# A change to a kernel

A Trainium2 kernel in raw Bass. Each change is traced through the code before it is run; then its result is given, and at the end why.

## The inputs

From the reference program:

~~~python
D_MODEL = 1024
BATCH = 1
SEQ = 256
DEPTH = 1
DEC_BATCH = 1
DEC_SEQ = 1024
PAST_LEN = 256
GRID_W = 64
EPS = 1e-6
D_FOURIER = 256
N_FOURIER_GROUPS = 4
D_FOURIER_GROUP = D_FOURIER // N_FOURIER_GROUPS
D_CONV = 256
CONV_WIDTH = 31
D_MLSTM = 512
N_HEADS_M = 4
HEAD_DIM_M = D_MLSTM // N_HEADS_M
N_DIRS = 2
CHUNK = 128
N_GATES = 2 * N_DIRS * N_HEADS_M
D_MIX = D_FOURIER + D_CONV + D_MLSTM
D_IN_PROJ = D_FOURIER + 2 * D_CONV + 4 * D_MLSTM + N_GATES
N_EXPERTS = 16
N_EXPERT_GROUPS = 4
EXPERTS_PER_GROUP = N_EXPERTS // N_EXPERT_GROUPS
TOP_K = 2
D_EXPERT = 256
N_MOD = 6
kernel_name = 'hybrid_fnet_conformer_mlstm_moe_diffusion_step'
~~~

The reference program's inputs, by name, type and shape:

~~~text
x_prompt: float32 [1, 256, 1024]
x_sample: float32 [1, 1024, 1024]
state_C: float32 [1, 1, 2, 4, 128, 128]
state_n: float32 [1, 1, 2, 4, 128]
state_m: float32 [1, 1, 2, 4]
c: float32 [1, 1024]
c_ctx: float32 [1024]
w_ada: float32 [1, 1024, 6144]
b_ada: float32 [1, 6144]
norm1_g: float32 [1, 1024]
norm2_g: float32 [1, 1024]
w_in: float32 [1, 1024, 2832]
w_fnet: float32 [1, 256, 256]
w_dw: float32 [1, 31, 256]
b_dw: float32 [1, 256]
conv_ln_g: float32 [1, 256]
conv_ln_b: float32 [1, 256]
w_pw: float32 [1, 256, 256]
b_gate: float32 [1, 16]
g_mh: float32 [1, 512]
w_out: float32 [1, 1024, 1024]
w_router: float32 [1024, 16]
b_router: float32 [16]
w_exp_gate: float32 [1, 16, 1024, 256]
w_exp_up: float32 [1, 16, 1024, 256]
w_exp_down: float32 [1, 16, 256, 1024]
final_g: float32 [1024]
~~~

## The kernel

This version passes the check below. Parts that the changes do not touch are left out, as marked.

~~~python
import numpy as np
import concourse.bass as bass
from concourse import mybir
from contextlib import ExitStack
F32 = mybir.dt.float32
F32R = mybir.dt.float32r
I32 = mybir.dt.int32
BF16 = mybir.dt.bfloat16
U32 = mybir.dt.uint32
ALU = mybir.AluOpType
ACT = mybir.ActivationFunctionType
AX = mybir.AxisListType
P = 128
D = 1024
KD = D // P
TP, TS = 256, 1024
T = TP + TS
NT = T // P
PT_TILES = TP // P
HT = T // 2
HTILES = NT // 2
GW = HT // 2
NH, HD = 4, 128
NE, NGRP, EPG = 16, 4, 4
FE = 256
# ... lines 26 to 28 left out
NCH = 23
XA, CA, GT, QQ, KK, OO = 0, 2, 4, 6, 10, 14
NSLOT = 18
NADA = 48
ADA_FIRST = 16
ROWG = 36
NBLK = 36
SK = 3
WARM = 3
HK = 4
MORE = 4
# ... lines 40 to 46 stand in the diff
NROWS1 = C_WDW + 2 * TAPS
def program(nc, a, o):
# ... lines 49 to 62 left out
    RA = sbuf("RA", [P, 8 * T])
    RS = sbuf("RS", [P, 4 * D])
    with nc.sbuf_tensor("slot_parts", [P, NSLOT * T], F32R) as slot_parts:
        aTl = slot_parts[:, 19 * D:19 * D + 2 * FE].rearrange("p (b j t) -> p b j t", b=2, j=2)
    RB = sbuf("RB", [P, NSLOT * T])
# ... lines 68 to 74 left out
    RC = sbuf("RC", [P, NT * NH * (HD + 1)])
# ... lines 76 to 78 left out
    RW = sbuf("RW", [P, 4 * D])
    RE = sbuf("RE", [P, 3 * T])
# ... lines 81 to 92 left out
    gvec = sbuf("gvec", [ROWG, 3])
# ... lines 94 to 110 left out
    def xtile(t):
        h, i = divmod(t, HTILES)
        base = (h * NSLOT + (10 if h == 0 else 0)) * HT + i * D
        return RB[:, base:base + D]
    def xntile(t):
        h, i = divmod(t, HTILES)
# ... lines 117 to 126 stand in the diff
    poscol = RB[:, posb + 512:posb + 1024]
    SPAN0 = HT - TP
    HEAD = SPAN0 - PAD
    va = HTILES * NH * (HD + 1)
    uhead = RC[:, va:va + 2 * (PAD + SPAN0)].rearrange("p (j t) -> p j t", j=2)
    ub = (NSLOT + OO) * HT
    urest = RB[:, ub:ub + 2 * (3 * PAD + HT)].rearrange("p (j t) -> p j t", j=2)
    psum = ctx.enter_context(nc.psum_tensor("psum", [P, 8, 512], F32))
# ... lines 135 to 189 left out
    def wout(k):
        reg = RS if k < 4 else RC
# ... lines 192 to 195 left out
    rb = (NSLOT + 10) * HT
    ga1 = RB[:, rb:rb + 2 * D].rearrange("p (s c) -> p s c", s=2)
    ga2 = RB[:, rb + 2 * D:rb + 4 * D].rearrange("p (s c) -> p s c", s=2)
    fg = RB[:, rb + 4 * D:rb + 5 * D]
    NX = 2
# ... lines 201 to 208 stand in the diff
    NTAB = 37 + NE + NE + P
# ... lines 210 to 217 left out
    idxS = maskb[:, 0:NBLK].bitcast(U32)
    idxsc = sbuf("idxsc", [P, 2, 1], U32)
    wslot, ofprompt = maskf[:, 0:NBLK], maskf[:, NBLK:2 * NBLK]
    idxU = maskb[:, NBLK:2 * NBLK + 1].bitcast(U32)
    idxc = sbuf("idxc", [P, 2, 1], U32)
    eidI = sbuf("eidI", [P, NBLK], I32)
    offI = sbuf("offI", [P, NBLK], I32)
    endI = sbuf("endI", [P, NE], I32)
# ... lines 226 to 232 stand in the diff
    xT = RW[:, 2 * D:4 * D].rearrange("p (b k t) -> p b k t", b=2, k=KD)
    mb = 3 * WE
    act_g = RB[:, mb:mb + 2 * FE].rearrange("p (b f) -> p b f", b=2)
    act_a = RB[:, mb + 2 * FE:mb + 4 * FE].rearrange("p (b f) -> p b f", b=2)
    assert mb + 4 * FE <= 19 * D and 19 * D + 2 * FE <= rb + 2 * D
    G_U = SK * 2 * FE
    D_U = KD * 2 * FE
    SPLIT0 = 2 * NCH + HK + NT - 1 + 2 + NT - MORE
# ... lines 241 to 264 left out
    lg_ps = sem("lg_ps")
    lpart_ps = sem("lpart_ps")
# ... lines 267 to 271 left out
    tok_ps = sem("tok_ps")
    route_ok = sem("route_ok")
    w_full = sem("w_full")
# ... lines 275 to 288 left out
    idxs_ok = sem("idxs_ok")
# ... lines 290 to 297 left out
    pos_in = sem("pos_in")
# ... lines 299 to 301 left out
    cols_ps = sem("cols_ps")
# ... lines 303 to 305 left out
    ada_used = sem("ada_used")
    pos_rows = sem("pos_rows")
    mod_ok = sem("mod_ok")
# ... lines 309 to 394 left out
        last = n == NU - 1
# ... lines 396 to 399 left out
    xs_dram = nc.dram_tensor("xs_scratch", (TS, D), F32, kind="Internal").ap()
# ... lines 401 to 403 left out
    VBANK = ((4, 5, 6, 7, 0), (4, 5, 6, 7, 2))
# ... lines 405 to 415 left out
    GBANK = (0, 1, 2, 3)
# ... lines 417 to 423 left out
    def scratch(n, r=0):
        reg = (RE, RS, RC)[r]
# ... lines 426 to 431 left out
    wsum, eidf, blk0, third = scratch(NT), scratch(NBLK), scratch(NBLK), scratch(NBLK)
    BATCH = NT - 3
# ... lines 434 to 464 left out
    def _(sp):
        for t in range(HTILES):
            src = a["x_prompt"][t * P:(t + 1) * P] if t < PT_TILES else a["x_sample"][(t - PT_TILES) * P:(t - PT_TILES + 1) * P]
            sp.dma_start(xtile(t), src).then_inc(x_in[t], 16)
# ... lines 469 to 473 left out
        for h in range(2):
            n0 = h * NCH
            def load_proj(n, r, c, free):
                sp.wait_ge(wlo_ok, free)
                src = a["w_in"][c] if isinstance(c, int) else a["w_in"][bass.ds(c, 1)].rearrange("a p k n -> (a p) k n")
                sp.dma_start(raw[:, r], src).then_inc(raw_full[r], 16)
            def load_ada(i, r, used):
                sp.wait_ge(ada_used, used)
                src = a["w_ada"][bass.ds(i, 1)].rearrange("a p k n -> (a p) k n")
# ... lines 483 to 489 stand in the diff
                load_proj(n0, n0 % 2, 0, n0 - 1)
                first = 1
# ... lines 492 to 498 stand in the diff
                        row = (t - PT_TILES) * (P // GRID_W) + g
# ... lines 500 to 531 left out
        sp.wait_ge(ada_used, NADA)
        sp.dma_start(RA[0:2, fa:fa + Q4 + 1 + P + 1], a["ctsx"]).then_inc(raw_full[1], 16)
# ... lines 534 to 541 left out
        for q in range(2):
            for n, p0 in ((ROWS64, 64), (ROWS96, 96)):
                src = a["b_ada64"] if p0 == 64 else a["b_ada96"]
                sp.dma_start(RA[p0 + q:p0 + q + 1, bada0:bada0 + n], src.rearrange("(a n) -> a n", a=1)).then_inc(pos_in, 16)
# ... lines 546 to 551 left out
        sp.dma_start(wr[:, :, :], a["w_router"]).then_inc(tab_in, 16)
# ... lines 553 to 582 left out
        def load_x(t):
            src = a["x_prompt"][t * P:(t + 1) * P] if t < PT_TILES else xs_dram[(t - PT_TILES) * P:(t - PT_TILES + 1) * P]
            sp.dma_start(xr[:, t % NX], src).then_inc(x_in[t], 16)
        def store_h2(t):
# ... lines 587 to 592 stand in the diff
            if t + NX < NT:
                sp.wait_ge(x1_ok, 2 * (t + 1))
# ... lines 595 to 618 stand in the diff
            e = sp.value_load(listI[0:1, n], min_val=0, max_val=NE - 1)
            return a["w_exp"][bass.ds(e, 1)].rearrange("a p n -> (a p) n")
        load_expert(2, listed(slice(2, 3)), 16 * WPART * 2)
        with sp.Fori(1, NE // 3) as i:
            for r in range(3):
                done = sp.value_load(endI[0:1, bass.ds(i * 3 + (r - 3), 1)], min_val=1, max_val=NBLK)
                src = listed(bass.ds(i * 3 + r, 1))
                sp.wait_ge(w_full, i * (48 * WPART) + 16 * WPART * r)
                sp.wait_ge(gu_ps, done)
                sp.wait_ge(wlo_ok, done * 3 + SPLIT0)
                load_expert(r, src, None)
        done = sp.value_load(endI[0:1, NE - 4:NE - 3], min_val=1, max_val=NBLK)
        src = listed(slice(NE - 1, NE))
        sp.wait_ge(gu_ps, done)
        sp.wait_ge(wlo_ok, done * 3 + SPLIT0)
# ... lines 634 to 640 stand in the diff
        sp.wait_ge(onehot, 4 + LATE)
        sp.wait_ge(added, pairs * 32 + 16 * (3 - LATE))
# ... lines 643 to 651 left out
    def _(gp):
        nc.gpsimd.memset(ident[:, :], 0.0).then_inc(ident_ok, 1)
        gp.wait_ge(ident_ok, 1)
        gp.affine_select(out=ident[:, :], in_=ident[:, :], compare_op=ALU.not_equal, fill=1.0, base=0,
                         pattern=[[-1, P]], channel_multiplier=1).then_inc(ident_ok, 1)
        nc.gpsimd.memset(mhalf[:, :], -0.5).then_inc(ident_ok, 1)
        nc.gpsimd.memset(ones1[:, :], 1.0).then_inc(ident_ok, 1)
        nc.gpsimd.memset(RC[:, 4 * D:5 * D], 0.0).then_inc(ident_ok, 1)
# ... lines 660 to 663 left out
        gp.wait_ge(const_ok, 3)
        gp.affine_select(out=maskf[:, :], in_=maskf[:, :], compare_op=ALU.is_ge, fill=NEG, base=0,
                         pattern=[[1, P]], channel_multiplier=-1).then_inc(const_ok, 1)
        gp.affine_select(out=maskb[:, :], in_=maskb[:, :], compare_op=ALU.is_ge, fill=NEG, base=0,
                         pattern=[[-1, P]], channel_multiplier=1).then_inc(const_ok, 1)
        gp.wait_ge(ident_ok, 4)
        for t in range(NT):
            gp.wait_ge(ss_ok, t + 1)
            nc.gpsimd.tensor_scalar(ss[:, 1, t:t + 1], ss[:, 0, t:t + 1], 1.0 / D, EPS, ALU.mult, ALU.add)\
                .then_inc(rstd_ok, 1)
            gp.wait_ge(rstd_ok, 2 * t + 1)
# ... lines 675 to 679 left out
        def head_rms(q):
            t = DONE[q][1]
            gp.wait_ge(hsq_ok, NH * (q + 1))
            nc.gpsimd.tensor_scalar(hss[:, 1, t], hss[:, 0, t], 1.0 / HD, EPS, ALU.mult, ALU.add).then_inc(hrs_ok, 1)
            gp.wait_ge(hrs_ok, 2 * q + 1)
            nc.gpsimd.tensor_tensor(hss[:, 2, t], hss[:, 1, t], mhalf[:, 0:NH], ALU.pow).then_inc(hrs_ok, 1)
        gp.wait_ge(ada_ev, KD + NADA - ADA_FIRST)
        gp.wait_ge(pos_in, 48 + 64)
        gp.wait_ge(cen_ok, 4)
        for p0, n in ((64, ROWS64), (96, ROWS96)):
            rows = RE[p0:p0 + 2, 0:n]
            nc.gpsimd.tensor_tensor(rows, rows, RA[p0:p0 + 2, bada0:bada0 + n], ALU.add).then_inc(mrow_ok, 1)
        gp.wait_ge(mrow_ok, 2)
        gp.wait_ge(zero_out, 16)
        nc.gpsimd.memset(vaug[:, :, :, HD], 1.0).then_inc(ones_ok, 1)
        gp.wait_ge(gtr_ps, 4)
        gp.wait_ge(mrow_out, 48)
        nc.gpsimd.memset(Cst[:, 0:2], 0.0).then_inc(ones_ok, 1)
        for n, (c, d, t) in enumerate(UNITS):
            gp.wait_ge(den_ok, 3 * (n + 1))
            if n == 0:
                gp.wait_ge(fn_ok, JOINED)
            nc.gpsimd.tensor_tensor(Hd[:, d, t].rearrange("p (h e) -> p h e", h=NH), numb[:, :, 0:HD],
                                    dens[:, 2, :].unsqueeze(2).broadcast_to([P, NH, HD]), ALU.mult).then_inc(h_ok, 1)
            for q in due(n, 0):
                gp.wait_ge(h_ok, n + 1)
# ... lines 706 to 708 left out
        gp.wait_ge(var_ps, 2)
        nc.gpsimd.memset(onesd[:, :], 1.0).then_inc(const_ok, 1)
        gp.wait_ge(conv, 2 * TAPS)
        nc.gpsimd.memset(upper, 1.0).then_inc(tab_ok, 1)
        gp.wait_ge(tab_ok, 1)
        gp.affine_select(out=upper, in_=upper, compare_op=ALU.is_ge, fill=0.0, base=-1,
                         pattern=[[1, P]], channel_multiplier=-1).then_inc(tab_ok, 1)
        def root(n, col):
            gp.wait_ge(ss_ok, n)
            nc.gpsimd.tensor_scalar(ss[:, 1, col:col + 1], ss[:, 0, col:col + 1], 1.0 / D, EPS, ALU.mult, ALU.add).then_inc(rstd_ok, 1)
            gp.wait_ge(rstd_ok, 2 * n - 1)
# ... lines 720 to 725 left out
        gp.wait_ge(route_ok, 2)
        for b in range(2):
            gp.wait_ge(h2_out[b], STORED)
        for r in range(2):
            nc.gpsimd.tensor_copy(idxc[:, r], idxU[:, r:r + 1]).then_inc(idx_ok, 1)
        for r in range(2):
            gp.wait_ge(idx_ok, r + 1)
            fetch(r)
        gp.wait_ge(xg_full[0], 16)
        nc.gpsimd.tensor_copy(idxc[:, 0], idxU[:, 2:3]).then_inc(idx_ok, 1)
        def add_rows(r, n, following):
            gp.wait_ge(yb_ok, n + 2)
            if not isinstance(n, int) or n > 0:
                gp.wait_ge(added, n * 16)
            gp.wait_ge(idxs_ok, n + 1)
# ... lines 741 to 749 stand in the diff
            gp.wait_ge(xg_full[1 - j], i * 16 + 16 * (j + 1))
            col = i * 2 + (3 + j)
            nc.gpsimd.tensor_copy(idxc[:, 1 - j], idxU[:, col:col + 1] if isinstance(col, int) else idxU[:, bass.ds(col, 1)])\
              .then_inc(idx_ok, 1)
# ... lines 754 to 759 stand in the diff
        with gp.Fori(0, pairs) as i:
# ... lines 761 to 763 left out
        for j in range(3 - LATE):
            add_rows(j % 2, pairs * 2 + (2 + j), bass.ds(pairs * 2 + (3 + j), 1))
        for t in range(NT):
            root(2 * NT + t + 1, t)
# ... lines 768 to 774 stand in the diff
                return
            for b in range(2):
                act.wait_ge(h2tr_ps, NT + b)
                nc.scalar.activation(cols[:, b], psum[:, 4 + b, :], ACT.Copy).then_inc(h2T_ok, 1)
        def logits_part(t):
            act.wait_ge(lpart_ps, t + 1)
            nc.scalar.activation(part[t % 2][:, :], psum[:, 6 if t < BATCH else 7, 256:256 + P], ACT.Copy).then_inc(lpart_ok, 1)
# ... lines 782 to 793 left out
        act.dma_start(rows1[:, :], a["rows1"]).then_inc(rows_in, 16)
# ... lines 795 to 801 stand in the diff
            act.dma_start(xs_dram[p0:p0 + P, :], xtile(t)).then_inc(xs_out, 16)
# ... lines 803 to 808 left out
        def first_rows(k):
            act.wait_ge(ada_used, 2 * (k + 1))
            rows = row1[:, 2 * k * P:2 * (k + 1) * P]
            nc.scalar.activation(rows, psum[:, 2 + k % 2, 0:2 * P], ACT.Copy).then_inc(ada_ev, 1)
# ... lines 813 to 818 left out
        def ada_part(j, used):
            act.wait_ge(ada_used, used)
# ... lines 821 to 824 left out
        def evac_half(h):
# ... lines 826 to 834 stand in the diff
                    act.wait_ge(hT_ok, 2 * (g - 1))
                for b, (c0, c1) in enumerate(((0, TP), (TP, HT))):
# ... lines 837 to 839 left out
        def evac_chunk(n1, bank, dst):
            act.wait_ge(cm_ps, n1)
            nc.scalar.activation(dst, psum[:, bank:bank + 2, 0:GW], ACT.Copy).then_inc(cm_ev, 1)
# ... lines 843 to 854 left out
        for h in range(2):
            n0 = h * NCH
            evac_half(h)
            if h == 0:
# ... lines 859 to 862 left out
                act.dma_start(acc_dram[T:T + P], RC[:, 4 * D:5 * D]).then_inc(zero_out, 16)
# ... lines 864 to 866 left out
            if h == 0:
                act.wait_ge(pos_in, 48)
            bank = 2 * (n0 % 2)
            cols = slice(h * HT, (h + 1) * HT)
            nc.scalar.activation(LI[:, cols].rearrange("p (g t) -> p g t", g=2), psum[0:ROWG, bank:bank + 2, 0:GW],
                                 ACT.Identity, bias=gvec[:, 0:1]).then_inc(gates_ev, 1)
            nc.scalar.activation(LF[:, cols].rearrange("p (g t) -> p g t", g=2),
                                 psum[64:64 + ROWG, bank:bank + 2, 0:GW], ACT.Copy).then_inc(cm_ev, 1)
# ... lines 875 to 900 left out
            nc.scalar.activation(PT[:, h, GT:GT + 2], PT[:, h, GT:GT + 2], ACT.Sigmoid).then_inc(gt_sig, 1)
            if h == 0:
                act.wait_ge(xs_out, 16 * (HTILES - PT_TILES))
# ... lines 904 to 921 left out
            for i in range(HTILES):
                if i < HTILES - 1:
                    act.wait_ge(vtok_ps, h * (HTILES - 1) + i + 1)
# ... lines 925 to 951 left out
        def gate_columns(q):
            act.wait_ge(gtr_ps, q + 1)
            src = psum[:, GBANK[q], 0:NT * ROWG].rearrange("p (t r) -> p t r", r=ROWG)
# ... lines 955 to 1033 left out
        def mix_high(t):
            h, cols = tile_cols(t)
            act.wait_ge(half_ps, t if t <= MORE else t + 1)
            nc.scalar.activation(mixp[:, 0], PT[:, h, 0:HK, cols], ACT.Copy).then_inc(whi_ok, 1)
        def heads_high(t):
            h, cols = tile_cols(t)
            if t == MORE:
                act.wait_ge(mod_ok, 2 * KD + 2)
# ... lines 1042 to 1045 left out
            nc.scalar.activation(headp[:, t % 2, 0], PT[:, h, QQ:QQ + 2, cols], ACT.Copy).then_inc(whi_ok, 1)
# ... lines 1047 to 1052 left out
        for t in range(NT):
# ... lines 1054 to 1057 left out
            if t == BATCH:
                act.wait_ge(lg_ps, BATCH)
                nc.scalar.activation(score[:, 0:BATCH * NE], psum[:, 6, 0:BATCH * NE], ACT.Sigmoid).then_inc(sig_ok, 1)
# ... lines 1061 to 1064 left out
            h2_transposed(t)
            logits_part(t)
# ... lines 1067 to 1073 stand in the diff
            nc.scalar.activation(xT[:, r, SK:KD].rearrange("p k t -> p (k t)"), xbanks[:, SK * P:D], ACT.Copy)
            nc.scalar.activation(xTh[:, r].rearrange("p k t -> p (k t)"), xbanks[:, 0:SK * P], ACT.Copy).then_inc(xt_ok, 1)
# ... lines 1076 to 1078 left out
        def gate_high(r, blk, read):
            need = act.value_load(eidI[0:1, blk], min_val=16 * WPART, max_val=16 * WPART * NE)
            off = act.value_load(offI[0:1, blk], min_val=0, max_val=2 * WE)
            act.wait_ge(w_full, need)
            if read is not None:
                act.wait_ge(gu_ps, read)
            nc.scalar.activation(esplit[:, r, 0, 0:G_U], wexp[:, bass.ds(off, G_U)], ACT.Copy).then_inc(whi_ok, 1)
        def down_high(r, blk, read):
            need = act.value_load(eidI[0:1, blk], min_val=16 * WPART, max_val=16 * WPART * NE)
            off = act.value_load(offI[0:1, blk], min_val=0, max_val=2 * WE)
            act.wait_ge(w_full, need)
# ... lines 1090 to 1094 left out
        def gate_silu(r, n):
            act.wait_ge(gu_ps, n)
            nc.scalar.activation(act_g[:, r], psum[:, r, 0:FE], ACT.Silu).then_inc(sg_ok, 1)
        act.wait_ge(o_ps, O_ALL)
        for b in range(2):
            act.wait_ge(h2_out[b], STORED)
# ... lines 1101 to 1108 stand in the diff
            for j in range(2):
                r = 1 - j
                a_high(j, i * 2 + (1 + j))
                x_chan(j, i * 2 + (3 + j))
# ... lines 1113 to 1127 left out
            row_high(b, n + (4 + b - LATE))
        for t in range(NT):
# ... lines 1130 to 1136 stand in the diff
        def ada(out, r):
            for k in range(KD):
                q = 32 * (k % 4)
                last = nc.tensor.matmul(out(q), silc[:, k, :], raw[:, r, k], start=(k < 4), stop=(k >= 4))
            last.then_inc(ada_used, 1)
        def positions(s0, s1):
            for s in range(s0, s1):
                nc.tensor.matmul(psum[:, 4 + s], possel[:, s, :], postab[:, :], start=True, stop=True)\
                    .then_inc(posr_ps, 1)
        def first_ada(k, filler=0):
            if k >= 2:
                pe.wait_ge(ada_ev, k - 1)
            pe.wait_ge(ada_in[k], 32)
            for kind in range(2):
                for c in range(KD):
                    g = 32 * (c % 4)
                    last = nc.tensor.matmul(psum[g:g + 2, 2 + k % 2, kind * P:(kind + 1) * P], silc[:, c, :], ada_raw(2 * k + kind)[:, c],
                                            start=(c < 4), stop=(c >= 4))
                last.then_inc(ada_used, 1)
                warm(filler)
        def mod_columns(k):
            pe.wait_ge(ada_ev, k + 1)
            for q in (2 * k, 2 * k + 1):
# ... lines 1160 to 1169 stand in the diff
        for h in range(2):
            n0 = h * NCH
            def input_transposes(k):
                g = h * KD + k
                if k == 0:
                    pe.wait_ge(xn_ok, HTILES * (h + 1))
                    pe.wait_ge(x_pos, 2 * (HTILES - PT_TILES)) if h == 0 else pe.wait_ge(v_ok, HTILES)
                if k == 1 and h == 1:
                    pe.wait_ge(part_ok, 14)
                    if h == 1:
                        pe.wait_ge(ada_ev, KD + 13)
                if k >= 2:
                    pe.wait_ge(f_ok, 2 * (g - 1))
                for i in range(HTILES):
                    bank, col = (4, i) if i < 2 else (5, i - 2)
                    last = nc.tensor.transpose(psum[:, 2 * (k % 2) + bank, col * P:(col + 1) * P],
                                               xntile(h * HTILES + i)[:, k * P:(k + 1) * P], ident[:, :])
                last.then_inc(tr_ps, 1)
# ... lines 1188 to 1195 left out
            def chunk(r, split, ev):
                pe.wait_ge(wlo_ok, split)
# ... lines 1198 to 1202 left out
            def first_block(k):
                pe.wait_ge(hT_ok, 2 * (KD * h + k + 1))
                last = block(n0 % 2, k)
# ... lines 1206 to 1220 stand in the diff
                pe.wait_ge(wlo_ok, n0 + 1)
                pe.wait_ge(cm_ev, evacuated(n0 - 1))
                for k in range(KD):
                    if k + 2 < KD:
                        input_transposes(k + 2)
# ... lines 1226 to 1243 left out
            def v_piece(c):
# ... lines 1245 to 1247 left out
                for i in range(HTILES):
                    bank = VBANK[h][i]
# ... lines 1250 to 1264 left out
            with pe.Fori(0, 2) as i:
                for j in range(2):
                    n = n0 + O0 + j
                    if j == 1:
                        pe.wait_ge(v_ok, HTILES * (h + 1))
                    chunk(n % 2, i * 2 + (n + 1), i * 2 + evacuated(n0 + V0 - 1 + j))
                    if h == 1:
                        if j == 0:
                            pe.wait_ge(v_ok, 2 * HTILES)
                        ada_slot(j, i * 16 + 16 * (14 + 1), i * 2 + (28 + j), i * 2 + (28 + j + KD - 1))
        pe.wait_ge(part_ok, NADA - ADA_FIRST)
        nc.tensor.matmul(psum[0:2, 7, P:2 * P], gsel, part[1][:, :], start=True, stop=True).then_inc(asum_ps, 1)
        def mm(out, lhsT, rhs, start=True, stop=True, **kw_):
            return nc.tensor.matmul(out, lhsT, rhs, start=start, stop=stop, **kw_)
        pe.wait_ge(v_ok, 2 * HTILES)
        pe.wait_ge(ada_ev, KD + NADA - ADA_FIRST)
# ... lines 1281 to 1360 left out
        pe.wait_ge(raw_full[2], 16 * ((NADA - ADA_FIRST) // 2 + 1))
# ... lines 1362 to 1368 left out
        def scores(n):
            c, d, t = UNITS[n]
            h, cols = tile_cols(t)
# ... lines 1372 to 1383 left out
        for n, (c, d, t) in enumerate(UNITS):
            h, cols = tile_cols(t)
# ... lines 1386 to 1427 left out
        def part_logits(t):
            pe.wait_ge(h2T_ok, t + 1)
            if t == BATCH:
                pe.wait_ge(mix_ok, NH * NT)
            for k in range(KD):
# ... lines 1433 to 1439 stand in the diff
            mm(psum[:, 6 if t < BATCH else 7, t * NE:(t + 1) * NE], part[t % 2][:, :], gsum4[:, :]).then_inc(lg_ps, 1)
# ... lines 1441 to 1447 left out
        for t in range(NT):
            h, cols = tile_cols(t)
            if t >= 2:
                pe.wait_ge(x1_ok, 2 * t - 3)
            for g, k in [(g, k) for g in range(2) for k in range(KD)] if t == NT - 1 else [(None, k) for k in range(KD)]:
# ... lines 1453 to 1461 left out
                if k == 2 and g == 0:
# ... lines 1463 to 1465 left out
                    positions_of(0, BATCH, psum[:, 6, 0:BATCH * NE]).then_inc(pos_ps, 1)
# ... lines 1467 to 1505 left out
        mm(psum[:, 1, 0:NE], onesd[:, :], total).then_inc(pos_ps, 1)
        def per_slot(rhs, bank, n, ready):
            pe.wait_ge(onehot, ready)
            for q in range(N2):
                last = mm(psum[:, bank, 0:n * NBLK], offhot(q), rhs[:, q], q == 0, q == N2 - 1)
            last.then_inc(tok_ps, 1)
        pe.wait_ge(x1_ok, X1_ALL)
# ... lines 1513 to 1520 stand in the diff
                pe.wait_ge(xt_ok, read)
                pe.wait_ge(xl_ok, read)
# ... lines 1523 to 1535 stand in the diff
                for xp, v in ((xTh, 0), (xTl, 0), (xTh, 1)):
                    last = mm(psum[:, r, :], xp[:, r, k], esplit[:, r, v, k * 2 * FE:(k + 1) * 2 * FE], False,
                              k == SK - 1 and v == 1)
            last.then_inc(gu_ps, 1)
            return off
# ... lines 1541 to 1545 left out
        def down(r, n, split, bank=2):
# ... lines 1547 to 1550 left out
            pe.wait_ge(wlo_ok, split)
            for g in range(2):
                for j in range(2):
                    c = G_U + j * D + g * 512
                    for ap, v in ((aTh, 0), (aTl, 0), (aTh, 1)):
                        last = mm(psum[:, bank + g, :], ap[:, r, j], esplit[:, r, v, c:c + 512], j == 0 and ap is aTh and v == 0,
# ... lines 1557 to 1565 stand in the diff
                x_trans(j, i * 16 + 32, i * 2 + (2 + j))
                gate_up(1 - j, bass.ds(i * 2 + (1 + j), 1), i * 2 + (2 + j), i * 6 + (SPLIT0 + 4 + 3 * j))
                down(j, i * 2 + (1 + j), i * 6 + (SPLIT0 + 3 + 3 * j))
        a_trans(0, pairs * 2 + 1)
        down(0, pairs * 2 + 1, pairs * 6 + (SPLIT0 + 3), 0)
# ... lines 1571 to 1581 left out
        pe.wait_ge(xt_ok, pairs * 2 + 2)
# ... lines 1583 to 1601 left out
    def _(dve):
        nc.vector.memset(psum[:, 2:4, :], 0.0).then_inc(wcol_ok, 1)
        dve.wait_ge(ident_ok, 2)
        nc.vector.tensor_reduce(gsum4[:, :], ident[:, :].rearrange("p (j q) -> p q j", j=4)[:, 0:NE, :], AX.X, ALU.add).then_inc(wcol_ok, 1)
# ... lines 1606 to 1612 stand in the diff
            dve.wait_ge(x_in[t], 32 if t == NT - 1 else 16)
            if t < HTILES:
# ... lines 1615 to 1618 left out
            else:
                dve.wait_ge(pos_rows, 16 * (NT - HTILES) * (P // GRID_W))
# ... lines 1621 to 1629 left out
        def modulation(k):
            dve.wait_ge(cols_ps, k + 2)
            kinds = slice(k, ADA_FIRST, KD)
            cols = psum[:, 2 + k % 2, 2 * P + 4 * k:2 * P + 4 * k + 4].rearrange("p (m s) -> p s m", s=2)
            nc.vector.tensor_tensor(mod[:, :, kinds], cols, bada[:, kinds].unsqueeze(1).broadcast_to([P, 2, 2]), ALU.add).then_inc(mod_ok, 1)
            dve.wait_ge(mod_ok, 2 * k + 1)
            g1 = colv[:, C_G1 + k:C_G1 + k + 1].unsqueeze(1).broadcast_to([P, 2, 1])
            nc.vector.scalar_tensor_tensor(sc1[:, :, k:k + 1], mod[:, :, KD + k:KD + k + 1], 1.0, g1, ALU.add, ALU.mult).then_inc(mod_ok, 1)
# ... lines 1638 to 1674 left out
        fw, bk = slice(0, NH), slice(32, 32 + NH)
        mprev, mlast, decs, deco = (small[:, i, :] for i in range(4))
        ch = lambda ap: ap.rearrange("p (c t) -> p c t", t=P)
        per = lambda ap, r, c0, c1: ap[r, c0 // P:c1 // P].unsqueeze(2).broadcast_to([NH, (c1 - c0) // P, P])
# ... lines 1679 to 1684 stand in the diff
            link(nc.vector.tensor_copy(rowE[fw, :], LI[fw, :]))
            link(nc.vector.tensor_scalar(rowD[fw, :], LF[fw, :], gvec[fw, 1:2], None, ALU.add))
# ... lines 1687 to 1735 left out
        def mix_tile(t):
            h, cols = tile_cols(t)
# ... lines 1738 to 1906 left out
        def mix_low(t):
            h, cols = tile_cols(t)
            dve.wait_ge(whi_ok, mix_split(t))
            nc.vector.tensor_tensor(mixp[:, 1], PT[:, h, 0:HK, cols], mixp[:, 0].bitcast(F32), ALU.subtract).then_inc(wlo_ok, 1)
        def heads_low(t):
            h, cols = tile_cols(t)
# ... lines 1913 to 1928 left out
        def then(ins):
            rsteps[0] += 1
            ins.then_inc(rstep, 1)
            dve.wait_ge(rstep, rsteps[0])
# ... lines 1933 to 1981 left out
        for q in range(2):
            nc.vector.scalar_tensor_tensor(A2[:, q], A2[:, q], 1.0, g2row, ALU.add, ALU.mult).then_inc(mod_ok, 1)
        def normed(t):
            q = 0 if t < PT_TILES else 1
            dve.wait_ge(rstd_ok, 2 * (NT + t + 1))
            if t == 0:
                dve.wait_ge(mod_ok, 2 * KD + 2)
# ... lines 1989 to 1999 left out
        for t in range(NT):
# ... lines 2001 to 2008 left out
            for i, c in enumerate(halves(t)):
# ... lines 2010 to 2015 left out
                nc.vector.tensor_tensor(x1[:, t % 2, c], x1[:, t % 2, c], xr[:, t % NX, c], ALU.add).then_inc(x1_ok, 1)
# ... lines 2017 to 2022 left out
            if t == BATCH:
                dve.wait_ge(sig_ok, 1)
                choose(0, BATCH, *pairs_a)
                nc.vector.nop().then_inc(onehot, 1)
# ... lines 2027 to 2033 left out
        both = big[:, 0:N2 * NE].rearrange("p (t j e) -> p t j e", j=2, e=NE)
# ... lines 2035 to 2054 left out
        nc.vector.tensor_tensor(blkhot[:, :, 1].rearrange("p (t j) b -> p t j b", j=2), inblk.rearrange("p (t j) b -> p t j b", j=2),
                                iota[:, 0:NT].unsqueeze(2).unsqueeze(3).broadcast_to([P, NT, 2, NBLK]), ALU.mult).then_inc(onehot, 1)
        ee = big[:, 0:NBLK * 15].rearrange("p (b e) -> p b e", e=15)
        then(nc.vector.tensor_tensor(ee, ends[:, 0:15].unsqueeze(1).broadcast_to([P, NBLK, 15]),
# ... lines 2059 to 2078 stand in the diff
        for j in range(2):
            then(nc.vector.tensor_scalar(tripm[:, j:j + 1], gsum[:, 0:1], -1.0 - j, None, ALU.add))
        nc.vector.memset(eidf[:, 0:1], 0.0).then_inc(dn_ps, 1)
        nc.vector.nop().then_inc(route_ok, 1)
# ... lines 2083 to 2096 left out
        nc.vector.nop().then_inc(route_ok, 1)
        def slot_weights():
            w20 = wtok[:, :, :].rearrange("p t j -> p (t j)")
            then(nc.vector.tensor_copy(wpart[:, 0], w20))
            then(nc.vector.tensor_tensor(wrest, w20, wpart[:, 0], ALU.subtract))
            then(nc.vector.tensor_copy(wpart[:, 1], wrest))
            then(nc.vector.tensor_tensor(wpart[:, 2], wrest, wpart[:, 1], ALU.subtract))
            for v in range(3):
                last = nc.vector.tensor_tensor(blkw[:, :, v], inblk, wpart[:, v].unsqueeze(2).broadcast_to([P, N2, NBLK]), ALU.mult)
            last.then_inc(onehot, 1)
        def slot_rows():
# ... lines 2108 to 2112 left out
            nc.vector.tensor_tensor(idxS[:, :], eidf, padrow, ALU.add).then_inc(route_ok, 1)
# ... lines 2114 to 2116 left out
        def slot_weights_in():
            dve.wait_ge(tok_ps, 2)
# ... lines 2119 to 2122 left out
        pairs = dve.value_load(tripm[0:1, 1:2], min_val=1, max_val=NBLK // 2 - 3)
        def product(r, n):
            dve.wait_ge(sg_ok, n)
            nc.vector.tensor_tensor(act_a[:, r], act_g[:, r], psum[:, r, FE:2 * FE], ALU.mult).then_inc(a_ok, 1)
# ... lines 2127 to 2130 left out
        def x_low(r, n):
            dve.wait_ge(xt_ok, n)
            nc.vector.tensor_tensor(xTl[:, r].rearrange("p k t -> p (k t)"), psum[:, 4, 0:SK * P],
                                    xTh[:, r].rearrange("p k t -> p (k t)"), ALU.subtract).then_inc(xl_ok, 1)
        def gate_low(r, blk, split):
            off = dve.value_load(offI[0:1, blk], min_val=0, max_val=2 * WE)
            dve.wait_ge(whi_ok, split)
            nc.vector.tensor_tensor(esplit[:, r, 1, 0:G_U], wexp[:, bass.ds(off, G_U)], esplit[:, r, 0, 0:G_U], ALU.subtract)\
                .then_inc(wlo_ok, 1)
        def down_low(r, blk, split):
            off = dve.value_load(offI[0:1, blk], min_val=0, max_val=2 * WE)
            for j in range(2):
                dve.wait_ge(whi_ok, split + j)
# ... lines 2144 to 2149 left out
        def scaled_rows(r, n, col, bank, gates):
# ... lines 2151 to 2154 left out
            nc.vector.scalar_tensor_tensor(yb[:, r].rearrange("p (b c) -> p b c", b=2), psum[:, bank:bank + 2, :], wslot[:, col],
                                           gates.rearrange("p (b c) -> p b c", b=2), ALU.mult, ALU.mult).then_inc(yb_ok, 1)
        def out_rows(r, n, col):
            gate_rows(n, col, gmix, n + 1)
# ... lines 2159 to 2172 stand in the diff
            a_low(j, 1 + j)
            x_low(j, 3 + j)
            down_low(1 - j, slice(1 + j, 2 + j), SPLIT0 + 5 + 3 * j)
            product(1 - j, 2 + j)
# ... lines 2177 to 2229 left out
def host_arrays(x):
# ... lines 2231 to 2239 left out
    for d in range(2):
        for kind in range(2):
            src = 2816 + d * 8 + kind * 4
# ... lines 2243 to 2325 left out
~~~

## The check

Each version is built for the chip and then run in the instruction-level simulator with its race detector on. The run must end, and the outputs must be finite and agree with the reference within bounds. A version can fail by a data race, a semaphore race, a deadlock, NaN or inf, wrong values, a read of memory that it has not written, or a refusal by the build. The simulator fills memory that was never written with NaN and refuses most reads of bytes that still belong to an earlier tile.

## Change 1, to the kernel above

~~~diff
--- before.py
+++ after.py
@@ -40,7 +40,7 @@
 LATE = 2
 HELD = (7, 9)
 LAG = 2
-FILL = (32, 36, 48, 62)
+FILL = (32, 36, 48, 52)
 NBMIN = 2 * T // P + 1
 NEG = -1.0e30
 C_CTX, C_C, C_G1, C_BDW, C_LNG, C_LNB, C_GMH, C_WDW = 0, 8, 16, 24, 26, 28, 30, 34
@@ -117,10 +117,11 @@
         base = (h * NSLOT + (0 if h == 0 else 8)) * HT + i * D
         return RB[:, base:base + D]
     rows_w = ident[:, :].bitcast(BF16)
-    ADA_HOME = [(RW, 2 * D), (RW, 3 * D)] + [(RC, i * D) for i in range(4)] + [(RB, NSLOT * HT + i * D) for i in range(ADA_FIRST - 6)]
+    ADA_HOME = ((RA, 0), (RA, 5), (RA, 1), (RA, 6), (RA, 2), (RA, 7), (RW, 2), (RW, 3),
+                (RA, 3), (RA, 8), (RC, 0), (RC, 1), (RA, 4), (RA, 9), (RC, 2), (RC, 3))
     def ada_raw(q):
-        reg, at = ADA_HOME[q]
-        return reg[:, at:at + D].rearrange("p (k n) -> p k n", k=KD)
+        reg, i = ADA_HOME[q]
+        return reg[:, i * D:(i + 1) * D].rearrange("p (k n) -> p k n", k=KD)
     possel = RB[0:16, 8 * HT:8 * HT + (HTILES - PT_TILES) * P].rearrange("r (i p) -> r i p", p=P)
     posb = (NSLOT + 16) * HT
     postab = RB[0:16, posb:posb + 512]
@@ -201,8 +202,11 @@
     xr = RB[:, 10 * HT:10 * HT + NX * D].rearrange("p (b c) -> p b c", b=NX)
     x1 = RA[:, 5 * D:7 * D].rearrange("p (b c) -> p b c", b=2)
     h2 = RE[:, 0:2 * D].rearrange("p (b c) -> p b c", b=2)
-    h2T = [RB[:, GT * HT:GT * HT + D].rearrange("p (k t) -> p k t", k=KD),
-           RB[:, (NSLOT + GT) * HT:(NSLOT + GT) * HT + D].rearrange("p (k t) -> p k t", k=KD)]
+    WE = KD * 2 * FE + 2 * D
+    FREED = HTILES
+    def h2T(t):
+        at = (NSLOT + GT) * HT if t % 2 else GT * HT if t < FREED else 10 * HT + NX * D + 8 * NE * (NT - 3)
+        return RB[:, at:at + D].rearrange("p (k t) -> p k t", k=KD)
     wr = sbuf("wr", [P, KD, 2 * NE])
     tabf = uprompt[:, :, :].rearrange("p a b -> p (a b)")
     upper = tabf[:, 0:P]
@@ -226,7 +230,6 @@
     listI = sbuf("listI", [P, NE], I32)
     trip = sbuf("trip", [P, 1], I32)
     tripm = sbuf("tripm", [P, 2], I32)
-    WE = KD * 2 * FE + 2 * D
     WPART = 3
     wexp = RB[:, 0:3 * WE]
     xg = RW[:, 0:2 * D].rearrange("p (b c) -> p b c", b=2)
@@ -483,7 +486,8 @@
                 sp.dma_start(raw[:, r], src).then_inc(raw_full[r], 16)
             if h == 0:
                 sp.dma_start(raw[:, 1], a["w_in"][1]).then_inc(raw_full[1], 16)
-                sp.wait_ge(ada_used, 2)
+                sp.wait_ge(ada_used, 8)
+                sp.dma_start(gvec[:, :], a["gvec"]).then_inc(pos_in, 16)
                 sp.dma_start(raw[:, 2], a["w_ada"][ADA_FIRST]).then_inc(raw_full[2], 16)
                 first = 2
             else:
@@ -492,7 +496,6 @@
             if h == 0:
                 sp.dma_start(raw[:, 3], a["w_ada"][ADA_FIRST + 1]).then_inc(raw_full[3], 16)
                 load_proj(2, 0, 2, 1)
-                sp.wait_ge(ada_used, ADA_FIRST)
                 for t in range(HTILES, NT):
                     sp.dma_start(xtile(t), a["x_sample"][(t - PT_TILES) * P:(t - PT_TILES + 1) * P, :]).then_inc(x_in[t], 16)
                     for g in range(P // GRID_W):
@@ -587,6 +590,14 @@
             sp.wait_ge(h2_ok, 2 * (t + 1) + (2 if t == NT - 1 else 0))
             sp.dma_start(h2_dram[t * P:(t + 1) * P], h2[:, t % 2]).then_inc(h2_out[t % 2], 16)
             sp.dma_start(acc_dram[t * P:(t + 1) * P], x1[:, t % 2]).then_inc(h2_out[t % 2], 16)
+        WP = WE // WPART
+        def load_part(r, src, q):
+            sp.dma_start(wexp[:, r * WE + q * WP:r * WE + (q + 1) * WP], src[:, q * WP:(q + 1) * WP]).then_inc(w_full, 16)
+        def load_expert(r, src, came):
+            if came is not None:
+                sp.wait_ge(w_full, came)
+            for q in range(WPART):
+                load_part(r, src, q)
         for t in range(NX):
             load_x(t)
         for t in range(NT):
@@ -595,24 +606,20 @@
                 load_x(t + NX)
             if t < NT - 1:
                 store_h2(t)
-        WP = WE // WPART
-        def load_expert(r, src, came):
-            if came is not None:
-                sp.wait_ge(w_full, came)
-            for q in range(WPART):
-                sp.dma_start(wexp[:, r * WE + q * WP:r * WE + (q + 1) * WP], src[:, q * WP:(q + 1) * WP]).then_inc(w_full, 16)
+            if FREED <= t < FREED + WPART:
+                sp.wait_ge(lpart_ps, FREED)
+                load_part(0, a["w_exp"][0], t - FREED)
         sp.wait_ge(o_ps, O_ALL)
         sp.wait_ge(x1_ok, X1_ALL)
         sp.wait_ge(wlo_ok, SPLIT0)
+        sp.wait_ge(lpart_ps, NT - 1)
         load_expert(1, a["w_exp"][1], None)
         store_h2(NT - 1)
-        sp.wait_ge(lg_ps, NT)
-        load_expert(0, a["w_exp"][0], None)
         sp.wait_ge(mix_ok, NH * NT)
         for q in range(2):
             sp.dma_start(ga2[:, q], modrow_dram[q, 3 * D:4 * D].partition_broadcast(P)).then_inc(rows_b, 16)
         sp.dma_start(fg, a["final_g"].partition_broadcast(P)).then_inc(rows_b, 16)
-        sp.wait_ge(route_ok, 4)
+        sp.wait_ge(route_ok, 5)
         sp.wait_ge(xg_full[0], 16)
         sp.wait_ge(xg_full[1], 16)
         def listed(n):
@@ -634,7 +641,7 @@
         load_expert(0, src, 16 * WPART * (NE - 1))
         pairs = sp.value_load(tripm[0:1, 0:1], min_val=1, max_val=NBLK // 2 - 2)
         sp.wait_ge(out_done, 16 * 6)
-        sp.wait_ge(route_ok, 5)
+        sp.wait_ge(route_ok, 6)
         sp.wait_ge(tok_ps, 2)
         sp.dma_start(token, a["token"].partition_broadcast(P)).then_inc(tab_in, 16)
         sp.wait_ge(w_full, 16 * WPART * NE)
@@ -741,9 +748,6 @@
             nc.gpsimd.tensor_copy(idxsc[:, 1 - r], idxS[:, following]).then_inc(idxs_ok, 1)
             nc.gpsimd.indirect_dma_start(acc_dram, bass.IndirectOffsetOnAxis(ap=idxsc[:, r], axis=0), yb[:, r], None,
                                          compute_op=ALU.add).then_inc(added, 16)
-        gp.wait_ge(route_ok, 5)
-        nc.gpsimd.tensor_copy(idxsc[:, 0], idxS[:, 0:1]).then_inc(idxs_ok, 1)
-        pairs = gp.value_load(tripm[0:1, 1:2], min_val=1, max_val=NBLK // 2 - 3)
         def refill(i, j):
             gp.wait_ge(xt_ps, i * 2 + (j + 1))
             gp.wait_ge(idx_ok, i * 2 + (3 + j))
@@ -754,6 +758,9 @@
             fetch(j)
         for j in range(2):
             refill(0, j)
+        gp.wait_ge(route_ok, 6)
+        nc.gpsimd.tensor_copy(idxsc[:, 0], idxS[:, 0:1]).then_inc(idxs_ok, 1)
+        pairs = gp.value_load(tripm[0:1, 1:2], min_val=1, max_val=NBLK // 2 - 3)
         for j in range(2):
             refill(1, j)
             add_rows(j, j, slice(j + 1, j + 2))
@@ -768,7 +775,7 @@
     @block.scalar
     def _(act):
         def h2_transposed(t):
-            cols = h2T[t % 2][:, :, :].rearrange("p (b k) t -> p b (k t)", b=2)
+            cols = h2T(t).rearrange("p (b k) t -> p b (k t)", b=2)
             act.wait_ge(h2tr_ps, t + 1)
             if t < NT - 1:
                 nc.scalar.activation(cols, psum[:, 4:6, :], ACT.Copy).then_inc(h2T_ok, 1)
@@ -795,7 +802,6 @@
         act.dma_start(rows2[:, :], a["rows2"]).then_inc(rows_in, 16)
         act.dma_start(possel[:, :, :], a["possel"]).then_inc(pos_in, 16)
         act.dma_start(postab[:, :], a["postab"]).then_inc(pos_in, 16)
-        act.dma_start(gvec[:, :], a["gvec"]).then_inc(pos_in, 16)
         act.dma_start(poscol[:, :], a["poscol"]).then_inc(x_in[NT - 1], 16)
         def store_sample(t):
             p0 = (t - PT_TILES) * P
@@ -826,9 +832,11 @@
             for k in range(KD):
                 g = h * KD + k
                 if h == 0:
-                    first_rows(k)
                     if k == 0:
+                        first_rows(0)
                         high(0, 16, None)
+                    if k + 1 < KD:
+                        first_rows(k + 1)
                     act.wait_ge(mod_ok, 2 * (k + 1))
                 act.wait_ge(tr_ps, g + 1)
                 if g >= 2:
@@ -1067,7 +1075,6 @@
         act.wait_ge(lg_ps, NT)
         nc.scalar.activation(score[:, BATCH * NE:], psum[:, 7, BATCH * NE:NTE], ACT.Sigmoid).then_inc(sig_ok, 1)
         act.wait_ge(route_ok, 3)
-        pairs = act.value_load(tripm[0:1, 0:1], min_val=1, max_val=NBLK // 2 - 2)
         xbanks = psum[:, 4:6, :].rearrange("p b c -> p (b c)")
         def x_chan(r, n):
             act.wait_ge(xt_ps, n)
@@ -1101,8 +1108,10 @@
         gate_high(0, slice(0, 1), None)
         x_chan(0, 1)
         down_high(0, slice(0, 1), None)
+        act.wait_ge(route_ok, 4)
+        pairs = act.value_load(tripm[0:1, 0:1], min_val=1, max_val=NBLK // 2 - 2)
+        x_chan(1, 2)
         gate_silu(0, 1)
-        x_chan(1, 2)
         act.wait_ge(tok_ps, 2)
         gate_high(1, slice(1, 2), None)
         with act.Fori(0, pairs) as i:
@@ -1130,7 +1139,11 @@
             final_square(t)
     @block.tensor
     def _(pe):
+        def warm(n, bank=1):
+            for _ in range(n):
+                nc.tensor.matmul(psum[:, bank, 0:2 * P], rows_w[:, 0:P], rows_w[:, :], start=True, stop=True)
         pe.wait_ge(ident_ok, 2)
+        warm(18)
         pe.wait_ge(rows_in, 32)
         nc.tensor.transpose(psum[:, 7, 0:NROWS1], rows1[:, :], ident[0:NROWS1, 0:NROWS1])
         nc.tensor.transpose(psum[:, 7, NROWS1:NROWS1 + ADA_FIRST], rows2[:, :], ident[0:ADA_FIRST, 0:ADA_FIRST]).then_inc(cols_ps, 1)
@@ -1160,10 +1173,8 @@
                 last = nc.tensor.matmul(psum[:, 2 + k % 2, 2 * P + 2 * q:2 * P + 2 * q + 2], row1[:, q * P:(q + 1) * P], gsel,
                                         start=True, stop=True)
             last.then_inc(cols_ps, 1)
-        def warm(n, bank=1):
-            for _ in range(n):
-                nc.tensor.matmul(psum[:, bank, 0:2 * P], rows_w[:, 0:P], rows_w[:, :], start=True, stop=True)
-        pe.wait_ge(pos_in, 48)
+        warm(4)
+        pe.wait_ge(pos_in, 32)
         positions(0, HTILES - PT_TILES)
         pe.wait_ge(silc_ok, 1)
         pe.wait_ge(wcol_ok, 2)
@@ -1206,15 +1217,19 @@
                 if k == KD - 1:
                     last.then_inc(cm_ps, 1)
             if h == 0:
+                first_ada(0, WARM)
+                first_ada(1, WARM)
+                input_transposes(0)
+                mod_columns(0)
                 for k in range(KD):
-                    first_ada(k, WARM if k < 2 else 0)
-                    input_transposes(k)
-                    mod_columns(k)
-                    if k == 1:
+                    if k + 2 < KD:
+                        first_ada(k + 2)
+                    if k + 1 < KD:
+                        input_transposes(k + 1)
+                        mod_columns(k + 1)
+                    if k == 0:
                         pe.wait_ge(wlo_ok, 1)
-                    if k >= 1:
-                        first_block(k - 1)
-                first_block(KD - 1)
+                    first_block(k)
             else:
                 input_transposes(0)
                 input_transposes(1)
@@ -1433,7 +1448,7 @@
                 if k == 4 and t == NT - 1:
                     pe.wait_ge(h2T_ok, NT + 1)
                 g = 32 * (k % 4)
-                last = mm(psum[g:g + 32, 6 if t < BATCH else 7, 256:256 + P], wr[:, k], h2T[t % 2][:, k], k < 4, k >= 4)
+                last = mm(psum[g:g + 32, 6 if t < BATCH else 7, 256:256 + P], wr[:, k], h2T(t)[:, k], k < 4, k >= 4)
             last.then_inc(lpart_ps, 1)
         def logits(t):
             pe.wait_ge(lpart_ok, t + 1)
@@ -1513,8 +1528,6 @@
         warm(FILL[2], 3)
         per_slot(blkhot, 2, 2, 3)
         warm(FILL[3], 3)
-        pe.wait_ge(route_ok, 3)
-        pairs = pe.value_load(trip[0:1, 0:1], min_val=1, max_val=NBLK // 2 - 1)
         def x_trans(r, full, read):
             pe.wait_ge(xg_full[r], full)
             if read is not None:
@@ -1523,13 +1536,15 @@
             for k in range(KD):
                 last = nc.tensor.transpose(psum[:, 4 + k // 4, (k % 4) * P:(k % 4 + 1) * P], xg[:, r, k * P:(k + 1) * P], ident[:, :])
             last.then_inc(xt_ps, 1)
-        def gate_up(r, blk, have, split):
+        def gate_up(r, blk, have, split, between=None):
             need = pe.value_load(eidI[0:1, blk], min_val=16 * WPART, max_val=16 * WPART * NE)
             off = pe.value_load(offI[0:1, blk], min_val=0, max_val=2 * WE)
             pe.wait_ge(w_full, need)
             pe.wait_ge(xt_ok, have)
             for k in range(SK, KD):
                 mm(psum[:, r, :], xT[:, r, k], wexp[:, bass.ds(off + k * 2 * FE, 2 * FE)], k == SK, False)
+            if between is not None:
+                between()
             pe.wait_ge(xl_ok, have)
             pe.wait_ge(wlo_ok, split)
             for k in range(SK):
@@ -1557,9 +1572,11 @@
                                   j == 1 and v == 1)
             last.then_inc(dn_ps, 1)
         x_trans(0, 16, None)
-        gate_up(0, slice(0, 1), 1, SPLIT0 + 1)
+        pe.wait_ge(route_ok, 3)
+        gate_up(0, slice(0, 1), 1, SPLIT0 + 1, lambda: x_trans(1, 16, 1))
+        pe.wait_ge(route_ok, 4)
+        pairs = pe.value_load(trip[0:1, 0:1], min_val=1, max_val=NBLK // 2 - 1)
         per_slot(blkw, 3, 3, 4)
-        x_trans(1, 16, 1)
         with pe.Fori(0, pairs) as i:
             for j in range(2):
                 a_trans(j, i * 2 + (1 + j))
@@ -1606,7 +1623,7 @@
         dve.wait_ge(cols_ps, 1)
         nc.vector.tensor_copy(colv[:, :], psum[:, 7, 0:NROWS1]).then_inc(cols_ok, 1)
         nc.vector.tensor_copy(bada[:, :], psum[:, 7, NROWS1:NROWS1 + ADA_FIRST]).then_inc(cols_ok, 1)
-        dve.wait_ge(pos_in, 48)
+        dve.wait_ge(pos_in, 32)
         dve.wait_ge(x_in[NT - 1], 16)
         def add_pos(t):
             s = t - PT_TILES
@@ -1679,6 +1696,7 @@
         def gate_logs():
             dve.wait_ge(cm_ev, EV + 1)
             dve.wait_ge(gates_ev, 2)
+            dve.wait_ge(pos_in, 48)
             dve.wait_ge(u_ok, 4)
             link(nc.vector.memset(rowD, 0.0))
             link(nc.vector.memset(rowE, 0.0))
@@ -2059,20 +2077,21 @@
                                      iota[:, 0:NBLK].unsqueeze(2).broadcast_to([P, NBLK, 15]), ALU.is_le))
         then(nc.vector.tensor_scalar(counts, nblk, 0.0, None, ALU.is_gt))
         then(nc.vector.memset(counts[:, 0:2], 1.0))
+        dve.wait_ge(tok_ps, 1)
+        then(nc.vector.tensor_scalar(blk0, psum[:, 2, 0:NBLK], -1.0, 0.0, ALU.add, ALU.max))
+        nc.vector.memset(idxU[:, NBLK:NBLK + 1], 0).then_inc(route_ok, 1)
+        nc.vector.scalar_tensor_tensor(idxU[:, 0:NBLK], psum[:, 2, NBLK:2 * NBLK], float(P), blk0, ALU.mult, ALU.add).then_inc(route_ok, 1)
         then(nc.vector.tensor_tensor(ee, ee, counts[:, 0:15].unsqueeze(1).broadcast_to([P, NBLK, 15]), ALU.mult))
         then(nc.vector.tensor_reduce(eidf, ee, AX.X, ALU.add))
-        then(nc.vector.tensor_scalar(third, eidf, 1.0, 1.0, ALU.max, ALU.add))
+        then(nc.vector.tensor_scalar(third, eidf, 1.0, None, ALU.add))
         then(nc.vector.tensor_scalar(eidI[:, :], third, 16.0 * WPART, None, ALU.mult))
         m5 = big[:, 0:NBLK * 5].rearrange("p (b m) -> p b m", m=5)
         then(nc.vector.tensor_tensor(m5, eidf.unsqueeze(2).broadcast_to([P, NBLK, 5]),
                                      iota[:, 3:16:3].unsqueeze(1).broadcast_to([P, NBLK, 5]), ALU.is_ge))
-        dve.wait_ge(tok_ps, 1)
-        then(nc.vector.tensor_scalar(blk0, psum[:, 2, 0:NBLK], -1.0, 0.0, ALU.add, ALU.max))
-        nc.vector.memset(idxU[:, NBLK:NBLK + 1], 0).then_inc(route_ok, 1)
-        nc.vector.scalar_tensor_tensor(idxU[:, 0:NBLK], psum[:, 2, NBLK:2 * NBLK], float(P), blk0, ALU.mult, ALU.add).then_inc(route_ok, 1)
         then(nc.vector.tensor_reduce(third, m5, AX.X, ALU.add))
         then(nc.vector.scalar_tensor_tensor(eidf, third, -3.0, eidf, ALU.mult, ALU.add))
         then(nc.vector.tensor_scalar(offI[:, :], eidf, float(WE), None, ALU.mult))
+        nc.vector.nop().then_inc(route_ok, 1)
         then(nc.vector.tensor_scalar(eidf[:, 0:17], iota[:, 1:35:2], ends[:, 15:16], None, ALU.is_lt))
         then(nc.vector.tensor_reduce(gsum[:, 0:1], eidf[:, 0:17], AX.X, ALU.add))
         then(nc.vector.tensor_copy(trip[:, :], gsum[:, 0:1]))
@@ -2159,14 +2178,14 @@
             scaled_rows(r, n, col, 2, gmix)
         for b in range(2):
             dve.wait_ge(h2_out[b], STORED)
-        slot_weights()
         gate_low(0, slice(0, 1), SPLIT0 + 1)
         x_low(0, 1)
+        slot_weights()
         slot_rows()
+        x_low(1, 2)
+        product(0, 1)
         down_low(0, slice(0, 1), SPLIT0 + 2)
-        product(0, 1)
         slot_weights_in()
-        x_low(1, 2)
         gate_low(1, slice(1, 2), SPLIT0 + 4)
         gate_difference()
         for j in range(2):
~~~

### Trace

1. Hunks, in order.
   - FILL[3] drops to 52 (PE warm-up count).
   - `ADA_HOME` moves to RA/RW/RC, and `ada_raw` is now indexed in units of D.
   - `h2T` becomes a function with a new home at RB `10 * HT + NX * D + 8 * NE * (NT - 3)`; `WE` moves up.
   - SP: waits `ada_used` 8, loads gvec there, and drops the wait on `ADA_FIRST`.
   - SP: expert 0 is loaded in parts at t = 5, 6, 7; expert 1 waits `lpart_ps` NT-1; route_ok targets become 5 and 6.
   - Pool: the idxsc copy and `pairs` move after `refill(0, j)`.
   - ACT: `h2T(t)`, gvec load gone, `first_rows` one step earlier, `pairs` later, `x_chan(1, 2)` earlier.
   - PE: `warm(18)` and `warm(4)`, pos_in 32, the h = 0 projection loop is repipelined, `x_trans(1)` goes inside `gate_up`.
   - DVE: pos_in 32 then 48, idxU built earlier, the clamp on `third` goes, an extra route_ok nop, tail reordered.

2. `warm(18)` sits behind `pe.wait_ge(ident_ok, 2)`. It reads `rows_w`, which is ident seen as BF16, and writes bank 1, columns 0 to 255. The memset and affine_select of ident make ident_ok 2, so the bytes are written. bf16 operands with 256 columns into fp32 PSUM are legal. Closed.

3. pos_in. possel and postab on ACT give 32. The gvec load on SP comes after `sp.wait_ge(ada_used, 8)`. ada_used is raised by `first_ada`, which PE reaches only after `pe.wait_ge(pos_in, 32)`. So gvec's increments start after the first two loads have landed, and neither wait of 32 can be filled by gvec. DVE's first printed use of gvec, in `gate_logs`, follows its wait of 48. ACT has `act.wait_ge(pos_in, 48)` before the bias use. Closed.

4. Does `ada_used` 8 deadlock? Eight means `first_ada(0..3)`. PE runs first_ada 0, 1, transposes 0, mod_columns 0, first_ada 2, transposes 1, mod_columns 1, the wait on wlo_ok 1, first_block(0), first_ada 3. Chunk 0's load into raw slot 0 must come from left-out lines, since the printed `load_proj(n0, ...)` is in the else branch. ACT runs first_rows(0), `high(0, 16, None)`, first_rows(1), mod_ok 2, tr_ps 1. No printed edge leads back to SP past its wait. No cycle shows.

5. Dropped wait on `ADA_FIRST`. `xtile(5)` starts at RB 18*640 = 11520, exactly the old RB home `NSLOT * HT`. The new homes use no RB, so the overlap is gone. The x_in[9] wait of 16 for poscol could have been filled by the x tile 9 load, but that load follows `load_proj(2, 0, 2, 1)`, which waits wlo_ok 1. DVE raises wlo_ok, apparently after its poscol wait (that line is left out). Closed on the printed lines.

6. ADA homes in RA. Indices 0 to 9 times 1024 end at 10240 = 8*T, inside RA. Whether hT's layout meets a later home depends on left-out lines; no finding.

7. PSUM in the repipelined loop. `first_ada(k)` writes `psum[g:g + 2, 2 + k % 2, ...]`, columns 0 to 255, in all four quadrants. `mod_columns(k)` writes columns from 256 of the same bank. DVE's `modulation(k)` reads `psum[:, 2 + k % 2, 2 * P + 4 * k:...]`, all 128 partitions, after `dve.wait_ge(cols_ps, k + 2)`.
   Question: what keeps `first_ada(k + 2)` from writing that bank while modulation(k) reads it?
   First trip: mod_columns(0) raises cols_ps to 2 and DVE may begin reading bank 2, columns 256 to 259. The next PE call is `first_ada(2)`, also bank 2. Its waits are `pe.wait_ge(ada_ev, k - 1)`, so ada_ev 1, and `ada_in[2]`. ada_ev 1 comes from ACT's first_rows(0), already passed by mod_columns(0)'s wait `ada_ev, k + 1`. ada_in[2] counts weight loads. Neither follows mod_ok. Nothing printed orders the two.

8. In the old order, first_ada(2) came after first_block(0), which waits hT_ok 2, and ACT reaches that hT only after `act.wait_ge(mod_ok, 2 * (k + 1))`, so modulation(0) had read. In the new loop a middle trip, k = 3, runs first_ada(5) into bank 3 after first_block(2). That proves hT_ok 6 and hence mod_ok 6, which is modulation(2), bank 2. Modulation(3), bank 3, is uncovered. The last such trip, k = 5, leaves first_ada(7) against modulation(5) equally open. The columns differ, but the Trainium skill's page "PSUM — Partial Sum Buffer" says a TensorE write and a VectorE read in one bank and quadrant collide even at disjoint columns, and that guards go by bank × quadrant. This is an unordered bank conflict on six trips.

9. ACT's `first_rows(k + 1)` against modulation(k - 1) in the same bank: ACT has already waited mod_ok 2k. Ordered.

10. Expert loads. Expert 0 takes RB 0 to 6143 after lpart_ps 5; the even `h2T` at 2560 is last read for t = 4. The new h2T home is 6400 + 2048 + 896 = 9344 to 10367, inside expert 1's range 6144 to 12287, and lpart_ps 9 covers t = 8. Closed.

11. w_full. `third` is now eidf + 1, so a block of expert 0 needs 48. `load_expert(1, ..., None)` does not wait for expert 0's 48, and all six parts share w_full. "DMA: Bandwidth & Descriptors" warns that a later in-flight DMA's increments can fill an earlier count. The old minimum was 96, which both loads had to complete. So 48 could perhaps be met by a mix: a possible second fault, a semaphore one, met much later.

12. route_ok: memset 1, idxU 2, nop 3 after offI, then 4, 5, and idxS 6. ACT and PE wait 3 then 4, SP 5 and 6, Pool 2 and 6. The nop follows a `then` that waits rstep, so the data is complete. The earlier `tok_ps` 1 needs onehot 3, whose blkhot write precedes `ee`. Closed.

13. Tail. DVE's x_low(1, 2) needs x_chan(1, 2), which needs xt_ps 2 from the `between` call, which needs xl_ok 1 from x_low(0, 1), earlier in DVE. product(0, 1) needs gu_ps 1, which needs SPLIT0 + 1 from gate_low. Pool's refill(0, 1) needs only xt_ps 2 and idx_ok. No cycle.

14. Weighing. The fault met first is PE's first_ada(2) writing bank 2 unordered with DVE's modulation(0), at the start of the kernel and repeated each trip. The possible w_full mix comes later. The expected failure is a race report for a PSUM bank; the remaining doubt is whether the detector works by bank or by exact bytes.

Verdict before the run: it fails with a data race (chance of passing: 23 in 100).

### Result

The version failed with a data race.

~~~text
PsumBankConflict: PSUM bank conflict (core 0): DVE READ(psum) and the earlier PE WRITE(psum) both use PSUM bank 2, partitions 0-31, and nothing orders them: the earlier instruction is PE instruction #87 and engine DVE is only synchronized with PE instructions through #78.
Prior Instruction I-2882 :  PE Matmult out=[dt.float32@psum_set+1152:[[4096, 2], [1, 128]]] in=[dt.float32@RA_set+7168:[[10240, 128], [1, 128]], dt.float32@silc_set:[[16, 128], [1, 2]]] start_tensor_calc=True stop_tensor_calc=False tile_size=(128, 32) tile_position=(0, 0) 
Current Instruction I-6408 : DVE TensorTensor wait:S[cols_ps]>=2 out=[dt.float32@mod_set:[[32, 128], [8, 4]]] in=[dt.float32@psum_set+1280:[[4096, 128], [1, 2], [2, 2]], dt.float32@bada_set:[[16, 128], [0, 2], [8, 2]]] op=AluOpType.add  update:S[mod_ok]++1
~~~

## Trying a fix

Steps 7 and 8 found it: DVE I-6408 is `modulation(0)` reading bank 2, PE I-2882 (instruction #87) `first_ada(2)`; DVE's wait covers PE only through #78. `first_ada` needs modulation's `mod_ok`. For step 11's shared `w_full`, expert 1 is held until 48.

~~~diff
--- before.py
+++ after.py
@@ -614,5 +614,5 @@
         sp.wait_ge(wlo_ok, SPLIT0)
         sp.wait_ge(lpart_ps, NT - 1)
-        load_expert(1, a["w_exp"][1], None)
+        load_expert(1, a["w_exp"][1], 16 * WPART)
         store_h2(NT - 1)
         sp.wait_ge(mix_ok, NH * NT)
@@ -1160,4 +1160,5 @@
             if k >= 2:
                 pe.wait_ge(ada_ev, k - 1)
+                pe.wait_ge(mod_ok, 2 * (k - 1))
             pe.wait_ge(ada_in[k], 32)
             for kind in range(2):
~~~

For k from 2 to 7, `mod_ok` at 2 * (k - 1) puts `first_ada(k)` after `modulation(k - 2)`, whose `mod_columns(k - 2)` PE issued earlier, so the wait closes no printed cycle. With expert 1 held until expert 0's 48 increments have arrived, no later load can fill that count. The remaining risk lies in left-out lines: scratch shared with the new `h2T` home, the DVE loop around `modulation`, and the reordered tail. A pass is likelier than not. Chance of passing: 77 in 100.

The patched version passed the check.

The pass confirms that `first_ada` now follows the earlier read (not run on a chip). The patch cures the conflict. Its wait for 2 * (k - 1) also counts the scale step, which reads no PSUM, where 2 * k - 3 would cover the read. The `w_full` hold stops expert 1's load being issued while expert 0's is in flight; no run tested that hunk alone.

## Why change 1 failed

The rule is bank × quadrant: the PSUM skill page has a TensorE write and a VectorE read collide there even at disjoint columns. Before the change `first_block(k - 2)` stood ahead of `first_ada(k)`, and its `hT_ok` came through ACT's `act.wait_ge(mod_ok, 2 * (k + 1))`, which in ACT's trip `k - 2` protected the read. The new loop issues `first_ada(k)` ahead of `first_block(k - 2)`. On a chip overlapping accesses would raise `PSUM_COLLISION`, and colliding reads mostly get wrong data (not run).

The trace in hindsight. The forecast was right, and for the right cause: step 7 names the exact pair, and step 8 finds the lost order through `first_block(0)`. Its six trips, `first_ada(2)` to `first_ada(7)`, recount correctly; the message shows only the first.

The result settles step 14's doubt: the detector reports by bank and quadrant, since the columns are disjoint.

One step is false in a detail: step 13 says that `refill(0, 1)` "needs only xt_ps 2 and idx_ok", but it also waits for `xg_full[0]` to reach 32, which the fetch in `refill(0, 0)` raises, so its finding of no cycle stands.

Step 11's `w_full` mix likely does not hold: no wait orders expert 1's increments after the wait for 48, or after expert 0's increments, but ACT waits for `h2_out` at STORED before its wait for 48, and SP issues `store_h2(NT - 1)` behind both loads. The patched version holds expert 1 in any case, and no message named the mix.

Steps 4, 5 and 6 rested partly on left-out lines, with "apparently" in step 5.

To carry over. When a software-pipelined loop issues a matmul earlier into a PSUM bank that alternates by trip, find the wait that proves another engine's last read or write of that bank and quadrant has finished, even where the columns differ.
